# A change to a kernel

A Trainium2 kernel in raw Bass. Each change is traced through the code before it is run; then its result is given, and at the end why.

## The inputs

From the reference program:

~~~python
D_MODEL = 1024
BATCH = 1
SEQ = 1024
DEPTH = 2
DEC_BATCH = 8
DEC_SEQ = 1
PAST_LEN = 1024
PAGE_SIZE = 128
S5_WIDTH = D_MODEL // 2
S5_GROUP = 16
S5_GROUPS = S5_WIDTH // S5_GROUP
S5_STATE = 64
MLSTM_WIDTH = D_MODEL - S5_WIDTH
MLSTM_HEAD_DIM = 128
MLSTM_HEADS = MLSTM_WIDTH // MLSTM_HEAD_DIM
MLSTM_CHUNK = 64
ATT_HEAD_DIM = 128
ATT_HEADS = D_MODEL // ATT_HEAD_DIM
ATT_KV_HEADS = 2
ATT_GROUP = ATT_HEADS // ATT_KV_HEADS
ATT_WIDTH = ATT_HEADS * ATT_HEAD_DIM
IDX_HEADS = 8
IDX_DIM = 64
TOPK_MAX = 256
Q_BLOCK = 128
D_FF = 4 * D_MODEL
EPS = 1e-6
IN0_SIZES = (S5_WIDTH, MLSTM_WIDTH, MLSTM_WIDTH, MLSTM_WIDTH, MLSTM_WIDTH, MLSTM_HEADS, MLSTM_HEADS)
IN1_SIZES = (ATT_WIDTH, ATT_KV_HEADS * ATT_HEAD_DIM, ATT_KV_HEADS * ATT_HEAD_DIM, IDX_HEADS * IDX_DIM, IDX_DIM, IDX_HEADS)
IN0_WIDTH = sum(IN0_SIZES)
IN1_WIDTH = sum(IN1_SIZES)
kernel_name = "hybrid_s5_mlstm_dsa_decoder_step"
~~~

The reference program's inputs, by name, type and shape:

~~~text
x_prompt: float32 [1, 1024, 1024]
x_sample: float32 [8, 1, 1024]
state_s5_re: float32 [8, 32, 64]
state_s5_im: float32 [8, 32, 64]
state_mlstm_c: float32 [8, 4, 128, 128]
state_mlstm_n: float32 [8, 4, 128]
state_mlstm_m: float32 [8, 4]
cache_k: float32 [80, 128, 2, 128]
cache_v: float32 [80, 128, 2, 128]
cache_kidx: float32 [80, 128, 64]
page_table: int32 [8, 8]
norm_mix: float32 [2, 1024]
norm_mlp: float32 [2, 1024]
norm_final: float32 [1024]
w_in0: float32 [1024, 2568]
s5_lam_re: float32 [32, 64]
s5_lam_im: float32 [32, 64]
s5_log_dt: float32 [32]
s5_b_re: float32 [32, 64, 16]
s5_b_im: float32 [32, 64, 16]
s5_c_re: float32 [32, 16, 64]
s5_c_im: float32 [32, 16, 64]
s5_d: float32 [512]
w_glu: float32 [512, 512]
b_glu: float32 [512]
b_igate: float32 [4]
b_fgate: float32 [4]
w_out0: float32 [1024, 1024]
w_in1: float32 [1024, 2120]
w_out1: float32 [1024, 1024]
w_up: float32 [2, 1024, 4096]
w_down: float32 [2, 4096, 1024]
~~~

## The kernel

This version passes the check below. Parts that the changes do not touch are left out, as marked.

~~~python
import math
from contextlib import ExitStack
import concourse.bass as bass
import concourse.mybir as mybir
F32 = mybir.dt.float32
F32R = mybir.dt.float32r
I32 = mybir.dt.int32
ALU = mybir.AluOpType
ACT = mybir.ActivationFunctionType
AX_X = mybir.AxisListType.X
P = 128
D = 1024
KT = D // P
T = 1024
B = 8
# ... lines 16 to 18 left out
TB = T // P
# ... lines 20 to 23 left out
GC = 16
# ... lines 25 to 32 left out
DH = 128
# ... lines 34 to 39 left out
IDIM = 64
TOPK = 256
PAGE = 128
PAGES = 8
PAST = PAGE * PAGES
SB = B * PAGES
# ... lines 46 to 48 left out
        self.sem = ctx.enter_context(nc.semaphore(name))
        self.base = 0
    def at(self, n):
        return n + self.base
    def passed(self, n):
        self.base += n
# ... lines 55 to 59 left out
        self.ins, self.outs = ins, outs
        def sb(name, shape, dt=F32):
# ... lines 62 to 66 left out
        self.mark = sb("mark", [P, 4])
# ... lines 68 to 76 left out
        self.ps = [self.ps_pair[b // 2][:, (b % 2) * 512:(b % 2) * 512 + 512] for b in range(8)]
# ... lines 78 to 99 left out
        self.pe_a = signal("pe_a")
        self.pe_b = signal("pe_b")
        self.pe_c = signal("pe_c")
        self.pe_d = signal("pe_d")
        self.act_a = signal("act_a")
        self.act_b = signal("act_b")
        self.act_c = signal("act_c")
        self.act_d = signal("act_d")
        self.dve_a = signal("dve_a")
        self.dve_b = signal("dve_b")
        self.dve_c = signal("dve_c")
# ... lines 111 to 137 left out
    def tile(self, stack, name, shape, side="left"):
# ... lines 139 to 198 left out
def phase_load_x(m):
# ... lines 200 to 203 left out
    with nc.Block() as block:
# ... lines 205 to 211 left out
        def _(pool):
# ... lines 213 to 216 left out
            nc.gpsimd.affine_select(out=m.ident[:], in_=m.ident[:], compare_op=ALU.not_equal, fill=1.0,
                                    base=0, pattern=[[-1, P]], channel_multiplier=1).then_inc(m.consts_set.sem, 1)
        @block.tensor
        def _(pe):
# ... lines 221 to 235 left out
            nc.tensor.transpose(m.ps[6][:, 0:48], m.vec_rows[:], m.ident[0:48, 0:48]).then_inc(m.pe_b.sem, 1)
        @block.scalar
        def _(act):
# ... lines 239 to 243 left out
            for k in range(KT):
# ... lines 245 to 247 left out
                nc.scalar.copy(m.resid[:, k, T:N], b[2][:, 0:B]).then_inc(m.evac_a.sem, 1)
        @block.vector
        def _(dve):
# ... lines 251 to 256 left out
            dve.wait_ge(m.pe_b.sem, m.pe_b.at(1))
# ... lines 258 to 268 left out
def load_unit(sp, m, slot, j, src, raw=None):
# ... lines 270 to 276 left out
def split_unit(pool, m, slot, j, raw=None):
# ... lines 278 to 292 left out
def unit_matmuls(pe, m, slot, j, x_hi, x_lo, ready=None):
# ... lines 294 to 299 left out
        last = product_parts(m.nc, banks, m.w_hi[:, slot, k, :], m.w_lo[:, slot, k, :], x_hi[:, k], x_lo[:, k],
                             k == 0, k == KT - 1)
# ... lines 302 to 315 left out
def norm_dve(dve, m, gain):
    nc = m.nc
    for k in range(KT):
        dve.wait_ge(m.tiles_ready.sem, m.tiles_ready.at(k + 1))
        nc.vector.scalar_tensor_tensor(parts(m.x_lo[:, k, :]), m.resid[:, k, :], gain[:, k:k + 1], m.x_hi[:, k, :],
                                       ALU.mult, ALU.subtract).then_inc(m.lo_ready.sem, 1)
# ... lines 322 to 327 left out
        ins = nc.vector.tensor_scalar(m.inv_rms[:, token_cols(c)], m.ps[6 + c % 2][:, 0:CH], 1.0 / D, EPS, ALU.mult, ALU.add)
# ... lines 329 to 361 left out
        self.at = 0
    def take(self, *shape, parts=P):
        n = math.prod(shape)
        ap = self.flat[0:parts, self.at:self.at + n]
        self.at += n
        assert self.at <= self.flat.shape[1], self.at
        names = "abcd"[:len(shape)]
        spec = " ".join(names)
        return ap if len(shape) == 1 else ap.rearrange(f"p ({spec}) -> p {spec}", **dict(zip(names[1:], shape[1:])))
# ... lines 371 to 379 left out
    at = a.at
# ... lines 381 to 413 left out
    s.sign = early.take(1)
# ... lines 415 to 418 left out
    at = {}
# ... lines 420 to 427 left out
    for b, slot in enumerate(((11, 6), (12, 1), (12, 6), (13, 3), (15, 5), (16, 0), (16, 4), (17, 1))):
        put(*slot, "swap_in", b)
    for b, slot in enumerate(((12, 3), (13, 0), (13, 5), (14, 0), (16, 2), (16, 7), (17, 4), (17, 7))):
        put(*slot, "swap_out", b)
    for i, slot in enumerate(((14, 4), (14, 6), (15, 0), (15, 1), (15, 2), (17, 2), (17, 5), (17, 6), (18, 1), (18, 4),
                              (18, 6))):
# ... lines 434 to 438 left out
    for slot in sorted(at):
        order += at[slot]
    return at, order, {task: n for n, task in enumerate(order)}
def phase_in0(m):
# ... lines 443 to 458 left out
    def done(eng, *task):
        eng.wait_ge(m.side_done.sem, m.side_done.at(side_no[task] + 1))
    def free(*task):
        return m.side_free[side_no[task] % 2].sem
    def freed(eng, n):
        f = m.side_free[n % 2]
        eng.wait_ge(f.sem, f.at(n // 2 + 1))
# ... lines 466 to 470 left out
    with nc.Block() as block:
# ... lines 472 to 634 left out
        def _(act):
# ... lines 636 to 640 left out
            nc.scalar.activation(s.tmp[:, 0, :], s.tmp[:, 0, :], ACT.Exp).then_inc(m.act_b.sem, 1)
            act.wait_ge(m.dve_c.sem, m.dve_c.at(1))
# ... lines 643 to 645 left out
            def load_u():
# ... lines 647 to 649 left out
                for step in range(SC):
                    rows = slice(P - GC * step - GC, P - GC * step)
                    act.dma_start(s.u[rows, :, 0:NC], by_channel[:, :, NC * step:NC * step + NC]).then_inc(m.u_in.sem, 16)
                act.dma_start(s.u[P - GC:P, :, NC + 1:YW], by_channel[:, :, T:N]).then_inc(m.u_in.sem, 16)
                act.dma_start(s.u[0:GC, :, YW:UW], by_channel[:, :, T:N]).then_inc(m.u_in.sem, 16)
            def et(i):
                done(act, "et", i)
                nc.scalar.copy(s.et[:, quad(i)].rearrange("p g n -> p (g n)"), bank("et", i)).then_inc(free("et", i), 1)
# ... lines 658 to 690 left out
            def final(_):
# ... lines 692 to 694 left out
                nc.scalar.copy(fin[:, P:3 * P], out[:, P:3 * P]).then_inc(m.fin_set.sem, 1)
# ... lines 696 to 717 left out
        def _(dve):
# ... lines 719 to 749 left out
            def angles():
# ... lines 751 to 769 left out
                V.tensor_scalar(s.tmp[:, 2:4, :], s.tmp[:, 2:4, :], 3.1415925, -3.1415925, ALU.min, ALU.max
                                ).then_inc(m.dve_c.sem, 1)
            def powers():
                dve.wait_ge(m.act_b.sem, m.act_b.at(1))
# ... lines 774 to 831 left out
            def samples():
                done(dve, "s0", 0)
                rows = bank("s0", 0).rearrange("p (t b g) -> p t b g", t=2, b=B)
# ... lines 835 to 839 left out
                V.tensor_tensor(s.sv, rows[:, 1], over(s.coef[:, 0, :]), ALU.mult).then_inc(free("s0", 0), 1)
# ... lines 841 to 876 left out
            def c_first():
                done(dve, "c", 0)
                done(dve, "c", 1)
                rows = [bank("c", part).rearrange("p (g c) -> p g c", g=G) for part in range(2)]
# ... lines 881 to 886 left out
            def c_quad(i):
                rows = [bank("c", part).rearrange("p (g c) -> p g c", g=G)[:, quad(i)] for part in range(2)]
# ... lines 889 to 1031 left out
    for slot, q in enumerate(m.side_free):
        q.passed(len([n for n in range(len(side_order) - 1) if n % 2 == slot]))
# ... lines 1034 to 1037 left out
def phase_s5_glu(m):
# ... lines 1039 to 1046 left out
    with nc.Block() as block:
# ... lines 1048 to 1055 left out
        def _(dve):
# ... lines 1057 to 1072 left out
            for k in range(4):
                dve.wait_ge(m.act_b.sem, m.act_b.at(k + 1))
# ... lines 1075 to 1079 left out
        def _(act):
            for k in range(4):
                act.wait_ge(m.dve_a.sem, m.dve_a.at(k + 1))
                nc.scalar.activation(inner[:, k], inner[:, k], ACT.Tanh, scale=math.sqrt(2 / math.pi)).then_inc(m.act_a.sem, 1)
            for o in range(4):
                act.wait_ge(m.pe_a.sem, m.pe_a.at(o + 1))
                for c in range(CHUNKS):
                    last = nc.scalar.activation(gated[:, o, token_cols(c)], m.ps[3 * (o % 2) + c][:, 0:CH], ACT.Sigmoid,
                                                bias=m.b_glu[:, o:o + 1])
                last.then_inc(m.act_b.sem, 1)
        @block.tensor
        def _(pe):
            pe.wait_ge(m.dma_b.sem, m.dma_b.at(16))
            for o in range(4):
                if o >= 2:
                    pe.wait_ge(m.act_b.sem, m.act_b.at(o - 1))
# ... lines 1096 to 1112 left out
    s.bias = a.take(2, parts=MH)
# ... lines 1114 to 1144 left out
def phase_ml_gates(m):
    nc = m.nc
    s = ml_tiles(m)
    with nc.Block() as block:
        @block.sync
        def _(sp):
            sp.dma_start(s.bias[:, 0:1], m.ins["b_igate"].rearrange("(h a) -> h a", a=1)).then_inc(m.dma_a.sem, 16)
            sp.dma_start(s.bias[:, 1:2], m.ins["b_fgate"].rearrange("(h a) -> h a", a=1)).then_inc(m.dma_a.sem, 16)
# ... lines 1153 to 1171 left out
        def _(act):
            act.wait_ge(m.dve_a.sem, m.dve_a.at(1))
            nc.scalar.activation(s.tmp, s.tmp, ACT.Exp, scale=-1.0).then_inc(m.act_a.sem, 1)
            act.wait_ge(m.dve_b.sem, m.dve_b.at(1))
            nc.scalar.activation(s.tmp, s.tmp, ACT.Ln).then_inc(m.act_b.sem, 1)
            act.wait_ge(m.dve_c.sem, m.dve_c.at(1))
# ... lines 1178 to 1184 left out
        def _(dve):
# ... lines 1186 to 1195 left out
            dve.wait_ge(m.act_b.sem, m.act_b.at(1))
# ... lines 1197 to 1218 left out
            V.tensor_tensor(chunks(s.mask), chunks(s.ig), s.gap.unsqueeze(2).to_broadcast([MH, NMC, MC]),
                            ALU.add).then_inc(m.dve_c.sem, 1)
            dve.drain()
            V.memset(s.bias[:, 0:1], 0.0).then_inc(m.dve_d.sem, 1)
# ... lines 1223 to 1243 left out
def phase_ml_chunks(m):
    nc = m.nc
    s = m.ml
    scale = DH ** -0.5
# ... lines 1248 to 1250 left out
    with nc.Block() as block:
# ... lines 1252 to 1269 left out
        def _(pe):
            def scores(c, slot, first):
                load = m.dma_b if slot else m.dma_a
                pe.wait_ge(load.sem, load.at((c - slot) * 8 + 16))
                if not first:
                    pe.wait_ge(m.act_a.sem, m.act_a.at(c))
                    pe.wait_ge(m.dve_a.sem, m.dve_a.at(c))
                    pe.wait_ge(m.act_b.sem, m.act_b.at(c))
# ... lines 1278 to 1286 left out
            def combine(c, slot, first):
                pe.wait_ge(m.dve_a.sem, m.dve_a.at(c + 1))
                pe.wait_ge(m.act_b.sem, m.act_b.at(c + 1))
# ... lines 1290 to 1298 left out
                last.then_inc(m.pe_b.sem, 1)
            def turn(c):
                pe.wait_ge(m.dve_c.sem, m.dve_c.at(c + 1))
                for h in range(MH):
                    last = nc.tensor.transpose(m.ps[4 + h][:, W:W + DH], s.h_tok[:, h], m.ident[:])
                last.then_inc(m.pe_c.sem, 1)
# ... lines 1305 to 1320 left out
        def _(act):
            def chunk(c, first):
# ... lines 1323 to 1330 left out
                if not first:
                    act.wait_ge(m.pe_b.sem, m.pe_b.at(c))
# ... lines 1333 to 1337 left out
                last.then_inc(m.act_b.sem, 1)
                act.wait_ge(m.pe_b.sem, m.pe_b.at(c + 1))
# ... lines 1340 to 1348 left out
            nc.scalar.copy(s.n_rows[0:MH, 0], ps_a[0:MH, 0:P]).then_inc(m.act_d.sem, 1)
# ... lines 1350 to 1358 left out
        def _(dve):
            V = nc.vector
            def chunk(c, slot, first):
                dve.wait_ge(m.pe_a.sem, m.pe_a.at(c + 1))
                dve.wait_ge(m.pool_a.sem, m.pool_a.at(c + 1))
                if not first:
                    dve.wait_ge(m.pe_b.sem, m.pe_b.at(c))
                V.scalar_tensor_tensor(s.probs, heads(ps_s), scale, s.decays, ALU.mult, ALU.mult).then_inc(m.dve_a.sem, 1)
# ... lines 1367 to 1385 left out
                if not first:
                    dve.wait_ge(m.pe_c.sem, m.pe_c.at(c))
                V.tensor_tensor(s.h_tok, s.num[:, :, 0:DH], s.den[:, 0].unsqueeze(2).to_broadcast([P, MH, DH]),
                                ALU.mult).then_inc(m.dve_c.sem, 1)
                dve.wait_ge(m.pe_c.sem, m.pe_c.at(c + 1))
# ... lines 1391 to 1407 left out
def phase_ml_samples(m):
    nc = m.nc
    s = m.ml
    scale = DH ** -0.5
# ... lines 1412 to 1418 left out
    with nc.Block() as block:
        @block.sync
        def _(sp):
# ... lines 1422 to 1433 left out
            sp.wait_ge(m.act_b.sem, m.act_b.at(1))
# ... lines 1435 to 1437 left out
        def _(pe):
# ... lines 1439 to 1445 left out
            nc.tensor.matmul(m.ps[3][:, 0:MH * B], m.ones[:], s.prod.rearrange("p h b -> p (h b)"),
                             start=True, stop=True).then_inc(m.pe_b.sem, 1)
            def spread(b, slot, first):
                pe.wait_ge(m.dve_a.sem, m.dve_a.at(b + 1))
                if not first:
                    pe.wait_ge(m.dve_c.sem, m.dve_c.at(b - 1))
                nc.tensor.matmul(m.ps[4 + slot][:], m.ones[0:B, :], flat(v_one[slot]), start=True, stop=True
                                 ).then_inc(m.pe_c.sem, 1)
            def apply(b, slot):
                pe.wait_ge(m.dve_c.sem, m.dve_c.at(b + 1))
# ... lines 1456 to 1469 left out
        def _(act):
            def decayed(b, slot):
# ... lines 1472 to 1477 left out
                act.wait_ge(m.dve_c.sem, m.dve_c.at(b + 1))
# ... lines 1479 to 1485 left out
            act.wait_ge(m.pe_b.sem, m.pe_b.at(1))
            nc.scalar.copy(s.n_rows[0:B * MH, 1], m.ps[2][0:B * MH, 0:P]).then_inc(m.act_b.sem, 1)
        @block.vector
        def _(dve):
# ... lines 1490 to 1500 left out
            dve.wait_ge(m.pe_b.sem, m.pe_b.at(1))
# ... lines 1502 to 1511 left out
            def update(b, slot, last_pair):
                dve.wait_ge(m.pe_c.sem, m.pe_c.at(b + 1))
# ... lines 1514 to 1517 left out
                last.then_inc(m.dve_c.sem, 1)
# ... lines 1519 to 1544 left out
def phase_out(m, w_name):
# ... lines 1546 to 1549 left out
    with nc.Block() as block:
        @block.scalar
        def _(act):
            for k in range(KT):
                nc.scalar.copy(parts(x_hi[:, k]), m.normed[:, k]).then_inc(m.tiles_ready.sem, 1)
# ... lines 1555 to 1597 left out
        last = nc.vector.tensor_tensor(x, m.ps[3 * slot + c][:, 0:CH], x, ALU.add)
    last.then_inc(m.set_free.sem, 1)
def phase_mlp(m, layer):
# ... lines 1601 to 1605 left out
    with nc.Block() as block:
# ... lines 1607 to 1645 left out
        def _(act):
            norm_act(act, m, m.g_mlp[layer])
            norm_root(act, m)
            with act.Fori(0, FF_GROUPS * KT // 2) as i:
                for slot in range(2):
# ... lines 1651 to 1655 left out
                    nc.scalar.copy(parts(x), m.relu[slot]).then_inc(m.act_a.sem, 1)
        @block.vector
        def _(dve):
            norm_dve(dve, m, m.g_mlp[layer])
            dve.wait_ge(m.inv_done.sem, m.inv_done.at(1))
            def low_part(g, j, slot):
                u = j * 2 + slot
                dve.wait_ge(m.act_a.sem, m.act_a.at(g * KT + u + 1))
                nc.vector.tensor_tensor(flat(parts(m.h_lo[:, bass.ds(u, 1), :])), m.relu[slot],
                                        flat(m.h_hi[:, bass.ds(u, 1), :]), ALU.subtract).then_inc(m.dve_b.sem, 1)
            def rectify(g, j, slot, first=False):
# ... lines 1667 to 1675 left out
                nc.vector.memset(m.mark[:], 0.0).then_inc(m.set_free.sem, 1)
            def group(g, first):
                for slot in range(2):
                    rectify(g, 0, slot, first)
                with dve.Fori(1, KT // 2) as j:
# ... lines 1681 to 1685 left out
                with dve.Fori(0, KT // 2) as j:
# ... lines 1687 to 1689 left out
            with dve.Fori(1, FF_GROUPS) as g:
# ... lines 1691 to 1696 left out
def phase_final(m):
# ... lines 1698 to 1704 left out
    n_out = TB + 1
    with nc.Block() as block:
        @block.sync
        def _(sp):
            sp.dma_start(g_row, m.ins["norm_final"].partition_broadcast(P)).then_inc(m.dma_a.sem, 16)
            for t in range(n_out):
                sp.wait_ge(m.dve_b.sem, m.dve_b.at(t + 1))
                out = m.dma_c if t % 2 else m.dma_b
                if t < TB:
# ... lines 1714 to 1719 left out
        def _(pe):
            for t in range(n_out):
                n = P if t < TB else B
# ... lines 1723 to 1729 left out
        def _(act):
            for t in range(n_out):
                n = P if t < TB else B
# ... lines 1733 to 1736 left out
                for half in range(2):
                    last = nc.scalar.activation(sq[0:n, 512 * half:512 * half + 512], m.ps[2 * (t % 2) + half][0:n, :],
                                                ACT.Square, accum_out=st[0:n, half:half + 1])
                last.then_inc(m.act_a.sem, 1)
                act.wait_ge(m.dve_a.sem, m.dve_a.at(t + 1))
                nc.scalar.activation(st[0:n, 3:4], st[0:n, 2:3], ACT.Sqrt).then_inc(m.act_b.sem, 1)
        @block.vector
        def _(dve):
            V = nc.vector
            for t in range(n_out):
                n = P if t < TB else B
# ... lines 1748 to 1758 left out
                dve.wait_ge(m.act_b.sem, m.act_b.at(t + 1))
# ... lines 1760 to 1767 left out
    for x in (m.pe_a, m.act_a, m.act_b, m.dve_a, m.dve_b):
        x.passed(n_out)
QT, KT1, VT1, QIT, KI, KI2 = 0, 8, 10, 12, 16, 17
def score_width(i):
    return P * (i + 1)
def l1_tiles(m):
    s = m.l1 = Tiles()
    c = Carver(m.hidden[:])
    s.v_tok = c.take(TB, KVH * DH)
    s.score = [c.take(score_width(i)) for i in range(TB)]
    x = Carver(m.s5_small[:])
    s.w_tok = x.take(TB, IH)
    s.qi_s = x.take(B, 2, IH)
    s.w_s = x.take(B, parts=IH)
    s.table = x.take(B * PAGES, parts=1).bitcast(I32)
# ... lines 1783 to 1792 stand in the diff
    s.stat = x.take(16)
    s.page_score = x.take(PAGE + 1, parts=SB)
    s.last_row = x.take(B, parts=SB)
    s.pad = x.take(1, parts=SB)
    s.same = x.take(B, PAGES, parts=SB)
    s.before = x.take(B, PAGES, parts=SB)
    s.new_logit = x.take(B, AH)
    w = Carver(m.wts[:, 0])
    s.s_logit = w.take(PAGES, B, AH)
    s.rel = w.take(B, PAGES, IH)
    w = Carver(m.wts[:, 1])
    s.w_row = w.take(B, IH, parts=IH)
    s.w_all = w.take(B, IH)
# ... lines 1806 to 1809 left out
    s.last_val = w.take(B, parts=SB)
# ... lines 1811 to 1818 left out
def phase_in1(m):
# ... lines 1820 to 1824 left out
    with nc.Block() as block:
        @block.gpsimd
        def _(pool):
# ... lines 1828 to 1831 left out
            with pool.Fori(1, units // 2) as j:
# ... lines 1833 to 1835 left out
        def _(sp):
# ... lines 1837 to 1844 left out
            with sp.Fori(1, units // 2) as j:
# ... lines 1846 to 1849 left out
        def _(pe):
            norm_first_units(pe, m)
            with pe.Fori(1, units // 2) as j:
# ... lines 1853 to 1865 left out
        def _(dve):
            norm_dve(dve, m, m.g_mix[1])
            dve.wait_ge(m.inv_done.sem, m.inv_done.at(1))
            with dve.Fori(0, units // 2) as j:
# ... lines 1870 to 1886 left out
def phase_rows(m):
# ... lines 1888 to 1891 left out
    k_rows = r.take(TB, KVH * DH)
    ki_rows = r.take(TB, IDIM)
    smp = r.take(2 * KVH * DH + IDIM, parts=B)
    x = m.proj
    n_blocks = TB + 1
    with nc.Block() as block:
        @block.tensor
        def _(pe):
            for t in range(n_blocks):
                n = P if t < TB else B
# ... lines 1902 to 1910 left out
        def _(dve):
            V = nc.vector
            for t in range(TB):
# ... lines 1914 to 1931 left out
        def _(act):
            for t in range(TB):
                act.wait_ge(m.pe_a.sem, m.pe_a.at(t + 1))
                nc.scalar.copy(s.v_tok[:, t], m.ps[2 * (t % 2) + 1][:, 0:KVH * DH]).then_inc(m.act_a.sem, 1)
            act.wait_ge(m.pe_a.sem, m.pe_a.at(n_blocks))
            nc.scalar.copy(smp[:, KVH * DH:2 * KVH * DH], m.ps[1][0:B, 0:KVH * DH]).then_inc(m.act_b.sem, 1)
# ... lines 1938 to 1958 left out
        def _(sp):
            sp.dma_start(s.table, m.ins["page_table"].rearrange("(a b) j -> a (b j)", a=1)).then_inc(m.dma_a.sem, 16)
            sp.wait_ge(m.dve_a.sem, m.dve_a.at(TB))
            sp.dma_start(m.outs["p_k"].rearrange("b (t p) h d -> p (b t) (h d)", p=P), k_rows).then_inc(m.stored.sem, 16)
            sp.dma_start(m.outs["p_kidx"].rearrange("b (t p) d -> p (b t) d", p=P), ki_rows).then_inc(m.stored.sem, 16)
            sp.wait_ge(m.act_a.sem, m.act_a.at(TB))
            sp.dma_start(m.outs["p_v"].rearrange("b (t p) h d -> p (b t) (h d)", p=P), s.v_tok).then_inc(m.stored.sem, 16)
            sp.wait_ge(m.dve_b.sem, m.dve_b.at(1))
            sp.wait_ge(m.act_b.sem, m.act_b.at(1))
# ... lines 1968 to 1980 left out
def phase_index(m):
# ... lines 1982 to 1988 left out
    keys_t = [c.take(PAGES // 2, PAGE) for _ in range(B)]
# ... lines 1990 to 1992 left out
    first, gap = 3, 5
    with nc.Block() as block:
# ... lines 1995 to 2002 left out
        def _(pe):
            def prompt(n):
# ... lines 2005 to 2008 left out
                rows = slice(IDIM * half, IDIM * half + IDIM)
                for c in range(0, w, 512):
                    e = min(w, c + 512)
                    last = nc.tensor.matmul(m.ps[2 * (n % 3) + c // 512][:, 0:e - c], x[rows, QIT + h // 2, i * P:(i + 1) * P],
                                            x[rows, KI2 if half else KI, c:e], start=True, stop=True)
                last.then_inc(m.pe_a.sem, 1)
            def weights_and_new():
                pe.wait_ge(m.dve_b.sem, m.dve_b.at(1))
                nc.tensor.matmul(turned[:, 0:SB], m.ones[0:IH, :], s.w_row.rearrange("p b h -> p (b h)"), start=True, stop=True)
                nc.tensor.matmul(turned[:, SB:2 * SB], m.ones[0:IDIM, :], s.qk_new.rearrange("p b h -> p (b h)"),
                                 start=True, stop=True).then_inc(m.pe_b.sem, 1)
            def turn_keys(b):
                pe.wait_ge(m.page_in[b].sem, m.page_in[b].at(16 * PAGES))
                if b == 0:
                    pe.wait_ge(m.dve_c.sem, m.dve_c.at(1))
# ... lines 2024 to 2028 left out
                last.then_inc(m.pe_c.sem, 1)
            def key_logits(b):
                pe.wait_ge(m.dve_d.sem, m.dve_d.at(b + 1))
                for j in range(0, PAGES, 2):
                    at = (b * PAGES + j) * IH
                    last = nc.tensor.matmul(logits[:, at:at + 2 * IH], keys_t[b][:, j // 2],
                                            s.qi_s[:, b].rearrange("p a h -> p (a h)"), start=True, stop=True)
                last.then_inc(m.pe_d.sem, 1)
            for n in range(len(steps)):
# ... lines 2038 to 2042 left out
                if n >= first + 3 and (n - first - 3) % gap == 0 and (n - first - 3) // gap < B:
                    key_logits((n - first - 3) // gap)
            pe.wait_ge(m.dve_e.sem, m.dve_e.at(1))
            nc.tensor.transpose(turned[0:SB, 0:PAGE], s.tok_score.rearrange("p b j -> p (b j)"), m.ident[:]
                                ).then_inc(m.pe_b.sem, 1)
# ... lines 2048 to 2059 left out
        def _(dve):
# ... lines 2061 to 2066 left out
            def weights_and_new():
                dve.wait_ge(m.pe_b.sem, m.pe_b.at(1))
                V.tensor_copy(s.w_all.rearrange("p b h -> p (b h)"), turned[:, 0:SB])
                V.tensor_copy(s.new_idx.rearrange("p b h -> p (b h)"), turned[:, SB:2 * SB]).then_inc(m.dve_c.sem, 1)
# ... lines 2071 to 2074 left out
                V.reduce_sum(s.new_score, s.new_idx, AX_X)
                V.reduce_sum(s.pad, s.last_row, AX_X)
                V.drain()
                V.tensor_scalar(s.pad, s.pad, -NEG, NEG, ALU.mult, ALU.add)
                V.tensor_tensor(s.last_val, s.new_score[0:SB], s.last_row, ALU.mult)
                V.drain()
                V.reduce_sum(s.page_score[:, PAGE:PAGE + 1], s.last_val, AX_X)
                V.drain()
                V.tensor_tensor(s.page_score[:, PAGE:PAGE + 1], s.page_score[:, PAGE:PAGE + 1], s.pad, ALU.add)
            def keep_keys(b):
                dve.wait_ge(m.pe_c.sem, m.pe_c.at(b + 1))
                V.tensor_copy(keys_t[b].rearrange("p j k -> p (j k)"), turned).then_inc(m.dve_d.sem, 1)
# ... lines 2087 to 2106 left out
            V.reduce_sum(s.tok_score.rearrange("p b j -> p (b j)"), s.rel.rearrange("p b j h -> p (b j) h"), AX_X
                         ).then_inc(m.dve_e.sem, 1)
            dve.wait_ge(m.pe_b.sem, m.pe_b.at(2))
            V.tensor_copy(s.page_score[:, 0:PAGE], turned[0:SB, 0:PAGE])
        @block.gpsimd
        def _(pool):
            for i in range(2, TB):
                pool.wait_ge(m.dve_a.sem, m.dve_a.at(IH * (i - 1)))
                diag = s.score[i][:, i * P:(i + 1) * P]
                nc.gpsimd.affine_select(out=diag, in_=diag, compare_op=ALU.is_ge, fill=NEG, base=0,
# ... lines 2117 to 2120 left out
    for q in (m.pe_c, m.pe_d, m.dve_d):
        q.passed(B)
    for q in (m.dve_b, m.dve_c, m.dve_e):
        q.passed(1)
    m.pe_b.passed(2)
    for q in m.page_in:
        q.passed(16 * PAGES)
def phase_topk(m):
    nc = m.nc
    s = m.l1
    r = Carver(m.resid[:])
    sets = [(0, s.page_score, SB)] + [(i, s.score[i], P) for i in range(2, TB)]
    by_act = (3, 4, 5)
    marks = [r.take(x.shape[1]) for _, x, _ in sets]
# ... lines 2135 to 2147 stand in the diff
            for b in range(B):
                for j in range(PAGES):
                    page = sp.value_load(s.table[0:1, b * PAGES + j:b * PAGES + j + 1], min_val=0, max_val=n_pages - 1)
                    if j == 0 and b >= 2:
                        sp.wait_ge(m.pe_b.sem, m.pe_b.at(KVH * (b - 1)))
                    sp.dma_start(k_pages[b % 2][:, j], m.ins["cache_k"][bass.ds(page, 1)].rearrange("a p h d -> p (a h d)")
                                 ).then_inc(m.page_in[b].sem, 16)
        @block.tensor
        def _(pe):
            def turn_keys(t):
                b, g = tasks[t]
                if g == 0:
                    pe.wait_ge(m.page_in[b].sem, m.page_in[b].at(16 * PAGES))
                if t >= 2:
                    pe.wait_ge(m.dve_c.sem, m.dve_c.at(t - 1))
                    pe.wait_ge(m.act_b.sem, m.act_b.at(t - 1))
                for j in range(PAGES):
                    last = nc.tensor.transpose(m.ps_pair[t % 2][:, j * PAGE:(j + 1) * PAGE],
                                               k_pages[b % 2][:, j, g * DH:(g + 1) * DH], m.ident[:])
                last.then_inc(m.pe_b.sem, 1)
            def key_logits(t):
                b, g = tasks[t]
                pe.wait_ge(m.dve_c.sem, m.dve_c.at(t + 1))
                pe.wait_ge(m.act_b.sem, m.act_b.at(t + 1))
                for j in range(PAGES):
                    at = (j * B + b) * AH + g * AG
                    last = nc.tensor.matmul(s_bank[:, at:at + AG], keys_t[t % 2][:, j], s.q_s[:, b, g * AG:(g + 1) * AG],
                                            start=True, stop=True)
# ... lines 2176 to 2191 stand in the diff
            pe.wait_ge(m.dve_e.sem, m.dve_e.at(1))
            nc.tensor.transpose(news[:, SB:2 * SB], s.page_score[:, 0:PAGE], m.ident[0:SB, 0:SB])
            nc.tensor.matmul(news[:, 2 * SB:2 * SB + B], m.ones[0:SB, :], s.last_val, start=True, stop=True
# ... lines 2195 to 2305 stand in the diff
                tau, cnt, need = s.tau[0:n, i:i + 1], s.cnt[0:n, i:i + 1], s.need[0:n, i:i + 1]
                V.tensor_scalar(junk[0:n, 0:w], x, tau, 0.0, ALU.is_gt, ALU.add, accum_out=cnt)
                if i:
                    V.tensor_scalar(equal[0:n, 0:w], x, tau, None, ALU.is_equal)
                    V.drain()
                    V.tensor_scalar(need, cnt, -1.0, float(TOPK), ALU.mult, ALU.add)
# ... lines 2312 to 2318 stand in the diff
                V.tensor_tensor_scan(rank[0:n, 0:w], equal[0:n, 0:w], equal[0:n, 0:w], 0.0, ALU.add, ALU.max)
                V.drain()
                V.scalar_tensor_tensor(rank[0:n, 0:w], rank[0:n, 0:w], need, equal[0:n, 0:w], ALU.is_le, ALU.mult)
                V.drain()
                V.tensor_tensor(rank[0:n, 0:w], rank[0:n, 0:w], junk[0:n, 0:w], ALU.add)
                V.drain()
                V.tensor_scalar(x, rank[0:n, 0:w], -NEG, NEG, ALU.mult, ALU.add)
                V.drain()
                if i == 0:
                    V.tensor_scalar(s.last_val, s.last_row, x[:, PAGE:PAGE + 1], None, ALU.mult).then_inc(m.dve_e.sem, 1)
            dve.wait_ge(m.pe_d.sem, m.pe_d.at(1))
            V.tensor_copy(s.mask_t.rearrange("p b j -> p (b j)"), news[:, SB:2 * SB])
            V.tensor_copy(s.mask_new, news[:, 2 * SB:2 * SB + B])
            V.tensor_copy(s.new_logit.rearrange("p b h -> p (b h)"), news[:, 0:SB])
            dve.wait_ge(m.pe_c.sem, m.pe_c.at(2 * B))
            V.drain()
            V.tensor_tensor(s.s_logit, s_bank[:].rearrange("p (j b h) -> p j b h", j=PAGES, b=B),
# ... lines 2336 to 2344 stand in the diff
        q.passed(1)
    for q in m.page_in:
        q.passed(16 * PAGES)
def phase_attend(m):
    nc = m.nc
    s = m.l1
    scale = DH ** -0.5
    r = Carver(m.resid[:])
    q = [r.take(P) for _ in range(2)]
    masked = [r.take(T) for _ in range(2)]
    probs_t = r.take(TB, P)
    o_tok = [r.take(DH) for _ in range(2)]
    ps_s = [m.ps_pair[0], m.ps_pair[1]]
# ... lines 2358 to 2361 left out
    with nc.Block() as block:
        n_units = TB * AH
        @block.sync
        def _(sp):
# ... lines 2366 to 2370 left out
            for i in range(TB):
# ... lines 2372 to 2374 left out
                with sp.Fori(1 if i == 0 else 0, AH // 2) as j:
# ... lines 2376 to 2378 left out
        def _(pe):
# ... lines 2380 to 2390 left out
            def turn_probs(n, slot, i, first):
                pe.wait_ge(m.act_a.sem, m.act_a.at(n + 1))
                if not first:
                    pe.wait_ge(m.act_b.sem, m.act_b.at(n))
# ... lines 2395 to 2397 left out
                last.then_inc(m.pe_b.sem, 1)
            def values(n, g, i, first):
                pe.wait_ge(m.act_b.sem, m.act_b.at(n + 1))
                pe.wait_ge(m.dve_b.sem, m.dve_b.at(n + 1))
                if not first:
                    pe.wait_ge(m.dve_c.sem, m.dve_c.at(n))
# ... lines 2404 to 2406 left out
                last.then_inc(m.pe_c.sem, 1)
            def turn(n, slot, first):
                pe.wait_ge(m.dve_c.sem, m.dve_c.at(n + 1))
# ... lines 2410 to 2412 left out
            for i in range(TB):
# ... lines 2414 to 2424 left out
                with pe.Fori(1, AH // 2 - 1) as j:
# ... lines 2426 to 2437 left out
        def _(dve):
            V = nc.vector
            def mask(n, slot, i, first):
# ... lines 2441 to 2443 left out
                V.memset(m.mark[:, 0:1], 0.0)
                if not first:
                    dve.wait_ge(m.pe_b.sem, m.pe_b.at(n - 1))
                V.memset(m.mark[:, 1:2], 0.0)
                V.tensor_tensor_reduce(masked[slot][:, 0:w], ps_s[slot][:, 0:w], s.score[i], 1.0, -3e38, ALU.add, ALU.max,
                                       st[:, a:a + 1])
                V.drain()
                V.tensor_scalar(st[:, a + 1:a + 2], st[:, a:a + 1], -scale, None, ALU.mult).then_inc(m.dve_a.sem, 1)
            def copy_t(n, slot, i):
                half = (i + 1) // 2
                dve.wait_ge(m.pe_b.sem, m.pe_b.at(n + 1))
                V.memset(m.mark[:, 2:3], 0.0)
                ins = V.tensor_copy(probs_t[:, 0:half].rearrange("p a n -> p (a n)"), ps_t[:, 0:half * P]) if half else \
                    V.memset(m.mark[:, 3:4], 0.0)
                ins.then_inc(m.dve_b.sem, 1)
            def norm(n, slot):
# ... lines 2460 to 2462 left out
                dve.wait_ge(m.pe_c.sem, m.pe_c.at(n + 1))
                V.tensor_scalar(o_tok[slot], ps_o[:, 0:DH], st[:, a + 3:a + 4], None, ALU.mult).then_inc(m.dve_c.sem, 1)
            for i in range(TB):
# ... lines 2466 to 2479 left out
        def _(act):
            def exps(n, slot, i):
# ... lines 2482 to 2484 left out
                nc.scalar.activation(masked[slot][:, 0:w], masked[slot][:, 0:w], ACT.Exp, bias=st[:, a + 1:a + 2],
                                     scale=scale, accum_out=st[:, a + 2:a + 3]).then_inc(m.act_a.sem, 1)
            def rest(n, h, slot, i):
                half = (i + 1) // 2
                act.wait_ge(m.pe_b.sem, m.pe_b.at(n + 1))
                act.wait_ge(m.dve_b.sem, m.dve_b.at(n + 1))
                nc.scalar.copy(probs_t[:, half:i + 1].rearrange("p a n -> p (a n)"), ps_t[:, half * P:(i + 1) * P]
                               ).then_inc(m.act_b.sem, 1)
                act.wait_ge(m.pe_d.sem, m.pe_d.at(n + 1))
                nc.scalar.copy(flat(m.normed[:, bass.ds(h, 1), i * P:(i + 1) * P]), ps_ot[:, 0:P]).then_inc(m.act_c.sem, 1)
# ... lines 2495 to 2509 left out
def phase_attend_samples(m):
    nc = m.nc
    s = m.l1
    scale = DH ** -0.5
# ... lines 2514 to 2527 left out
    with nc.Block() as block:
# ... lines 2529 to 2533 left out
        def _(dve):
            V = nc.vector
            V.tensor_reduce(flat3(s.top), s.s_logit.rearrange("p j b h -> p (b h) j"), AX_X, ALU.max).then_inc(m.dve_a.sem, 1)
# ... lines 2537 to 2544 left out
            V.tensor_tensor(s.new_p, s.new_logit, s.top, ALU.subtract).then_inc(m.dve_b.sem, 1)
            dve.wait_ge(m.act_a.sem, m.act_a.at(1))
            V.reduce_sum(flat3(s.total), s.s_logit.rearrange("p j b h -> p (b h) j"), AX_X).then_inc(m.dve_a.sem, 1)
# ... lines 2548 to 2552 left out
            V.tensor_tensor(by_j, by_j, flat3(s.total).unsqueeze(1).to_broadcast([P, PAGES, BH]), ALU.mult).then_inc(m.dve_c.sem, 1)
# ... lines 2554 to 2560 left out
            dve.wait_ge(m.pe_b.sem, m.pe_b.at(B))
# ... lines 2562 to 2564 left out
        def _(act):
# ... lines 2566 to 2568 left out
            nc.scalar.activation(flat3(s.new_p), flat3(s.new_p), ACT.Exp, scale=scale).then_inc(m.act_a.sem, 1)
# ... lines 2570 to 2572 left out
        def _(pe):
# ... lines 2574 to 2579 left out
            pe.wait_ge(m.dve_c.sem, m.dve_c.at(1))
            for b in range(B):
# ... lines 2582 to 2587 left out
                last.then_inc(m.pe_b.sem, 1)
# ... lines 2589 to 2627 left out
    arrays, ins, outs = {}, {}, {}
# ... lines 2629 to 2631 left out
        ins[name] = nc.dram_tensor(f"in_{name}", a.shape, _mybir.dt.from_np(a.dtype), kind="ExternalInput").ap()
    for name, shape in _OUTS:
# ... lines 2634 to 2637 left out
~~~

## The check

Each version is built for the chip and then run in the instruction-level simulator with its race detector on. The run must end, and the outputs must be finite and agree with the reference within bounds. A version can fail by a data race, a semaphore race, a deadlock, NaN or inf, wrong values, a read of memory that it has not written, or a refusal by the build. The simulator fills memory that was never written with NaN and refuses most reads of bytes that still belong to an earlier tile.

## Change 1, to the kernel above

~~~diff
--- before.py
+++ after.py
@@ -1783,10 +1783,10 @@
     s.q_s = x.take(B, AH)
     s.cand = x.take(TB)
     s.cnt = x.take(TB)
-    s.prefix = x.take(TB).bitcast(I32)
-    s.key = x.take(TB).bitcast(I32)
-    s.flip = x.take(TB).bitcast(I32)
-    s.bit = x.take(TB).bitcast(I32)
+    s.base = x.take(TB).bitcast(I32)
+    s.keep = x.take(TB).bitcast(I32)
+    s.sign = x.take(TB)
+    s.after = x.take(TB)
     s.tau = x.take(TB)
     s.need = x.take(TB)
     s.limit = x.take(TB)
@@ -2135,13 +2135,22 @@
     junk = r.take(T)
     equal = r.take(T)
     rank = marks[-1]
-    SIGN = -2 ** 31
     c = Carver(m.normed[:])
     k_pages = [c.take(PAGES, KVH * DH) for _ in range(2)]
     keys_t = [c.take(PAGES, PAGE) for _ in range(2)]
     tasks = [(b, g) for b in range(B) for g in range(KVH)]
     s_bank, counts, news = m.ps[4], m.ps[5], m.ps[6]
     n_pages = m.ins["cache_k"].shape[0]
+    BITS = 31
+    def copy_keys(eng, t):
+        slot = t % 2
+        eng.wait_ge(m.pe_b.sem, m.pe_b.at(t + 1))
+        if t >= 2:
+            eng.wait_ge(m.pe_c.sem, m.pe_c.at(t - 1))
+        if eng is nc.scalar:
+            nc.scalar.copy(keys_t[slot][:, 4:8].rearrange("p j k -> p (j k)"), m.ps[2 * slot + 1][:]).then_inc(m.act_b.sem, 1)
+        else:
+            nc.vector.tensor_copy(keys_t[slot][:, 0:4].rearrange("p j k -> p (j k)"), m.ps[2 * slot][:]).then_inc(m.dve_c.sem, 1)
     with nc.Block() as block:
         @block.sync
         def _(sp):
@@ -2176,16 +2185,17 @@
                 last.then_inc(m.pe_c.sem, 1)
             pe.wait_ge(m.dve_d.sem, m.dve_d.at(1))
             nc.tensor.matmul(news[:, 0:SB], m.ones[:], s.new_logit.rearrange("p b h -> p (b h)"), start=True, stop=True)
-            for step in range(32):
-                if step % 2 == 0:
+            for step in range(-1, BITS):
+                if step >= 0 and step % 2 == 0:
                     turn_keys(step // 2)
                 elif step > 1:
                     key_logits(step // 2 - 1)
-                pe.wait_ge(m.dve_b.sem, m.dve_b.at(step + 1))
+                pe.wait_ge(m.dve_b.sem, m.dve_b.at(step + 2))
                 nc.tensor.matmul(counts[0:SB, 0:1], s.same.rearrange("p b j -> p (b j)"), s.cnt[0:SB, 0:1],
                                  start=True, stop=True).then_inc(m.pe_a.sem, 1)
+            key_logits(2 * B - 2)
             key_logits(2 * B - 1)
-            pe.wait_ge(m.dve_b.sem, m.dve_b.at(33))
+            pe.wait_ge(m.dve_b.sem, m.dve_b.at(BITS + 2))
             nc.tensor.matmul(counts[0:SB, 0:1], s.same.rearrange("p b j -> p (b j)"), s.cnt[0:SB, 0:1], start=True, stop=True)
             nc.tensor.matmul(counts[0:SB, 1:2], s.before.rearrange("p b j -> p (b j)"), s.cnt[0:SB, 1:2],
                              start=True, stop=True).then_inc(m.pe_a.sem, 1)
@@ -2195,111 +2205,101 @@
                              ).then_inc(m.pe_d.sem, 1)
         @block.scalar
         def _(act):
-            def four(i, first):
-                for quarter in range(4):
-                    act.wait_ge(m.dve_a.sem, m.dve_a.at(i * 4 + quarter + 1))
-                    for mark, (n, x, rows) in zip(marks, sets):
-                        if n in by_act:
-                            last = nc.scalar.activation(mark, x, ACT.Sign, bias=s.cand[:, n:n + 1], scale=-1.0,
-                                                        accum_out=s.cnt[:, n:n + 1])
-                    last.then_inc(m.act_a.sem, 1)
-                    if quarter % 2:
-                        slot = quarter // 2
-                        act.wait_ge(m.pe_b.sem, m.pe_b.at(i * 2 + slot + 1))
-                        if not first:
-                            act.wait_ge(m.pe_c.sem, m.pe_c.at(i * 2 + slot - 1))
-                        nc.scalar.copy(keys_t[slot][:, 4:8].rearrange("p j k -> p (j k)"), m.ps[2 * slot + 1][:]
-                                       ).then_inc(m.act_b.sem, 1)
-            four(0, True)
-            with act.Fori(1, 8) as i:
-                four(i, False)
+            for step in range(BITS):
+                act.wait_ge(m.dve_a.sem, m.dve_a.at(step + 1))
+                for mark, (n, x, rows) in zip(marks, sets):
+                    if n in by_act:
+                        last = nc.scalar.activation(mark, x, ACT.Sign, bias=s.cand[:, n:n + 1], scale=-1.0,
+                                                    accum_out=s.cnt[:, n:n + 1])
+                last.then_inc(m.act_a.sem, 1)
+                if step % 2:
+                    copy_keys(act, step // 2)
+            copy_keys(act, 2 * B - 1)
         @block.vector
         def _(dve):
             V = nc.vector
-            V.memset(s.prefix, 0)
-            V.memset(s.bit, SIGN)
             V.memset(s.cnt, 0.0)
+            V.memset(s.cand, 0.0)
             V.memset(s.need, 0.0)
+            V.memset(s.keep, 0)
+            V.memset(s.limit, 0.0)
             for g in range(KVH):
                 ins = V.tensor_tensor(s.new_logit[:, :, g * AG:(g + 1) * AG], s.q_s[:, :, g * AG:(g + 1) * AG],
                                       m.proj[:, KT1 + g, T:N].unsqueeze(2).to_broadcast([P, B, AG]), ALU.mult)
             ins.then_inc(m.dve_d.sem, 1)
-            V.memset(s.limit, 0.0)
-            V.drain()
+            V.drain()
+            width = lambda i, x: x.shape[1] if i else PAGES * x.shape[1]
             for i, x, n in sets:
-                w = x.shape[1] if i else PAGES * x.shape[1]
-                V.memset(s.limit[:, i:i + 1], w - 2 * TOPK + 0.5 if i in by_act else w - TOPK + 0.5)
-            V.drain()
-            def search(step):
-                V.tensor_tensor(s.key, s.prefix, s.bit, ALU.bitwise_or)
-                V.drain()
-                V.tensor_scalar(s.flip, s.key, 31, -1, ALU.arith_shift_right, ALU.bitwise_xor)
-                V.drain()
-                V.tensor_scalar(s.flip, s.flip, SIGN, None, ALU.bitwise_or)
-                V.drain()
-                V.tensor_tensor(s.cand.bitcast(I32), s.key, s.flip, ALU.bitwise_xor).then_inc(m.dve_a.sem, 1)
-                V.drain()
+                V.memset(s.limit[:, i:i + 1], width(i, x) - TOPK + 0.5)
+            V.drain()
+            def count(i, mark, x, n):
+                V.tensor_scalar(mark[0:n], x, s.cand[0:n, i:i + 1], 0.0, ALU.is_lt, ALU.add, accum_out=s.cnt[0:n, i:i + 1])
+                if i == 0:
+                    V.drain().then_inc(m.dve_b.sem, 1)
+            for mark, (i, x, n) in zip(marks, sets):
+                count(i, mark, x, n)
+            V.drain()
+            dve.wait_ge(m.pe_a.sem, m.pe_a.at(1))
+            V.tensor_copy(s.cnt[0:SB, 0:1], counts[0:SB, 0:1])
+            V.drain()
+            V.tensor_tensor(s.need, s.cnt, s.limit, ALU.is_gt)
+            V.tensor_scalar(s.after, s.limit, -1.0, TOPK - 0.5, ALU.mult, ALU.add)
+            V.drain()
+            V.tensor_scalar(s.sign, s.need, -2.0, 1.0, ALU.mult, ALU.add)
+            V.tensor_tensor(s.after, s.after, s.need, ALU.mult)
+            V.drain()
+            V.tensor_tensor(s.limit, s.limit, s.after, ALU.add)
+            for i, x, n in sets:
+                V.tensor_scalar(x, x, s.sign[0:n, i:i + 1], None, ALU.mult)
+            V.drain()
+            V.tensor_copy(s.after, s.limit)
+            V.memset(s.cand.bitcast(I32), 1 << (BITS - 1))
+            V.memset(s.base, 1 << (BITS - 2))
+            V.drain()
+            for i, x, n in sets:
+                if i in by_act:
+                    V.tensor_scalar(s.after[:, i:i + 1], s.limit[:, i:i + 1], 2.0, -0.5 - width(i, x), ALU.mult, ALU.add)
+            V.drain().then_inc(m.dve_a.sem, 1)
+            for step in range(BITS):
+                k = BITS - 1 - step
                 for mark, (i, x, n) in zip(marks, sets):
                     if i not in by_act:
-                        V.tensor_scalar(mark[0:n], x, s.cand[0:n, i:i + 1], 0.0, ALU.is_lt, ALU.add,
-                                        accum_out=s.cnt[0:n, i:i + 1])
-                        if i == 0:
-                            V.drain().then_inc(m.dve_b.sem, 1)
+                        count(i, mark, x, n)
+                if step >= 1:
+                    clear, bit = ~(1 << k), (1 << (k - 1) if k else 0)
+                    V.tensor_scalar(s.base, s.cand.bitcast(I32), clear, bit, ALU.bitwise_and, ALU.bitwise_or)
                 V.drain()
                 dve.wait_ge(m.act_a.sem, m.act_a.at(step + 1))
-                dve.wait_ge(m.pe_a.sem, m.pe_a.at(step + 1))
-                V.tensor_tensor(s.need[:, 1:TB], s.cnt[:, 1:TB], s.limit[:, 1:TB], ALU.subtract)
-                V.tensor_tensor(s.need[0:SB, 0:1], counts[0:SB, 0:1], s.limit[0:SB, 0:1], ALU.subtract)
+                V.tensor_tensor(s.keep[:, 1:TB], s.cnt[:, 1:TB], s.after[:, 1:TB], ALU.is_le)
+                dve.wait_ge(m.pe_a.sem, m.pe_a.at(step + 2))
+                V.tensor_tensor(s.keep[0:SB, 0:1], counts[0:SB, 0:1], s.after[0:SB, 0:1], ALU.is_le)
                 V.drain()
-                V.tensor_scalar(s.flip, s.need, 0.0, -1.0, ALU.is_le, ALU.mult)
+                ins = V.scalar_tensor_tensor(s.cand.bitcast(I32), s.keep, k, s.base, ALU.logical_shift_left, ALU.bitwise_or)
+                if step < BITS - 1:
+                    ins.then_inc(m.dve_a.sem, 1)
                 V.drain()
-                V.tensor_tensor(s.key, s.flip, s.bit, ALU.bitwise_and)
-                V.drain()
-                V.tensor_tensor(s.prefix, s.prefix, s.key, ALU.bitwise_or)
-                V.tensor_scalar(s.flip, s.bit, 1, None, ALU.logical_shift_right)
-                V.drain()
-                V.tensor_copy(s.bit, s.flip)
-                V.drain()
-            def four(i, first):
-                for quarter in range(4):
-                    search(i * 4 + quarter)
-                    if quarter % 2:
-                        slot = quarter // 2
-                        dve.wait_ge(m.pe_b.sem, m.pe_b.at(i * 2 + slot + 1))
-                        if not first:
-                            dve.wait_ge(m.pe_c.sem, m.pe_c.at(i * 2 + slot - 1))
-                        V.tensor_copy(keys_t[slot][:, 0:4].rearrange("p j k -> p (j k)"), m.ps[2 * slot][:]
-                                      ).then_inc(m.dve_c.sem, 1)
-            four(0, True)
-            with dve.Fori(1, 8) as i:
-                four(i, False)
-            V.tensor_scalar(s.flip, s.prefix, 31, -1, ALU.arith_shift_right, ALU.bitwise_xor)
-            V.drain()
-            V.tensor_scalar(s.flip, s.flip, SIGN, None, ALU.bitwise_or)
-            V.drain()
-            V.tensor_tensor(s.tau.bitcast(I32), s.prefix, s.flip, ALU.bitwise_xor)
+                if step % 2:
+                    copy_keys(dve, step // 2)
+            copy_keys(dve, 2 * B - 1)
+            V.scalar_tensor_tensor(s.after, s.cand, 0.75 * 2.0 ** -23, s.cand, ALU.mult, ALU.add)
             V.memset(s.cnt, 0.0)
-            V.memset(s.cand, 0.0)
             V.drain()
             for mark, (i, x, n) in zip(marks, sets):
                 if i in by_act:
-                    w = x.shape[1]
-                    tau = s.tau[:, i:i + 1]
-                    V.tensor_scalar(mark, x, tau, 0.0, ALU.is_gt, ALU.add, accum_out=s.cnt[:, i:i + 1])
-                    V.tensor_scalar(junk[:, 0:w], x, tau, -3e38, ALU.is_le, ALU.mult)
-                    V.drain()
-                    V.scalar_tensor_tensor(junk[:, 0:w], x, -1.0, junk[:, 0:w], ALU.mult, ALU.add)
-                    V.drain()
-                    V.reduce_max(s.cand[:, i:i + 1], junk[:, 0:w], AX_X)
-                    V.drain()
-            V.tensor_scalar(s.need, s.cand, -1.0, None, ALU.mult)
-            V.tensor_scalar(s.flip, s.cnt, TOPK - 0.5, -1.0, ALU.is_ge, ALU.mult)
-            V.drain()
-            V.tensor_tensor(s.key, s.tau.bitcast(I32), s.need.bitcast(I32), ALU.bitwise_xor)
-            V.drain()
-            V.tensor_tensor(s.key, s.key, s.flip, ALU.bitwise_and)
-            V.drain()
-            V.tensor_tensor(s.tau.bitcast(I32), s.tau.bitcast(I32), s.key, ALU.bitwise_xor)
+                    V.tensor_scalar(mark, x, s.after[:, i:i + 1], 0.0, ALU.is_lt, ALU.add, accum_out=s.cnt[:, i:i + 1])
+            V.tensor_copy(s.tau, s.cand)
+            V.drain()
+            V.tensor_tensor(s.need, s.cnt, s.limit, ALU.is_le)
+            V.tensor_tensor(s.after, s.after, s.cand, ALU.subtract)
+            V.drain()
+            V.tensor_tensor(s.after, s.after, s.need, ALU.mult)
+            for i, x, n in sets:
+                V.tensor_scalar(x, x, s.sign[0:n, i:i + 1], None, ALU.mult)
+            V.drain()
+            for i in by_act:
+                V.tensor_tensor(s.tau[:, i:i + 1], s.cand[:, i:i + 1], s.after[:, i:i + 1], ALU.add)
+            V.drain()
+            V.tensor_tensor(s.tau, s.tau, s.sign, ALU.mult)
             V.drain()
             for i, x, n in sets:
                 w = x.shape[1]
@@ -2312,7 +2312,7 @@
                 else:
                     V.tensor_scalar(equal[0:n, 0:w], x, tau, 0.0, ALU.is_equal, ALU.add, accum_out=s.cnt[0:n, 1:2])
                     V.drain().then_inc(m.dve_b.sem, 1)
-                    dve.wait_ge(m.pe_a.sem, m.pe_a.at(33))
+                    dve.wait_ge(m.pe_a.sem, m.pe_a.at(BITS + 2))
                     V.tensor_scalar(need, counts[0:SB, 0:1], -1.0, float(TOPK), ALU.mult, ALU.add)
                     V.drain()
                     V.tensor_tensor(need, need, counts[0:SB, 1:2], ALU.subtract)
@@ -2336,9 +2336,9 @@
                             s.mask_t.rearrange("p b j -> p j b").unsqueeze(3).to_broadcast([P, PAGES, B, AH]), ALU.add)
             V.tensor_tensor(s.new_logit, s.new_logit, s.mask_new.unsqueeze(2).to_broadcast([P, B, AH]), ALU.add)
     for q in (m.dve_a, m.act_a):
-        q.passed(32)
+        q.passed(BITS)
     for q in (m.dve_b, m.pe_a):
-        q.passed(33)
+        q.passed(BITS + 2)
     for q in (m.pe_b, m.pe_c, m.dve_c, m.act_b):
         q.passed(2 * B)
     for q in (m.dve_d, m.dve_e, m.pe_d):
~~~

### Trace

1. The hunks, in order.
- `l1_tiles`: four `take(TB)` fields `prefix, key, flip, bit` become `base, keep` (int32) and `sign, after` (fp32). The size is the same.
- `phase_topk` head: `SIGN` goes; `BITS = 31` and `copy_keys(eng, t)` come in, touching `keys_t`, ps[0..3], pe_b, pe_c, act_b, dve_c.
- PE: `range(-1, BITS)`, dve_b waits shifted by one, an extra `key_logits(2 * B - 2)`, final wait `BITS + 2`.
- ACT: the dynamic loop becomes 31 unrolled steps plus a final copy.
- DVE: sign test, negation of `x`, 31-bit search in `cand`, one-ulp correction, negation back.
- pe_a wait `BITS + 2`; `passed` counts 31 and 33.

2. Space: four fields of 8 words replace four of 8 words, so every later offset in `s5_small` is unchanged. The printed uses of the old names are all removed. Each new one gets a write before its first read: `keep` by `V.memset(s.keep, 0)`, `base` by `V.memset(s.base, 1 << (BITS - 2))`, `sign` and `after` by `tensor_scalar`.

3. Counts of dve_b and pe_a. The opening `count` for i = 0 brings dve_b to 1, steps 0..30 bring it to 32, and the `equal` drain to 33. PE waits `step + 2`: 1 at step -1, 2 at 0, 17 at 15, 32 at 30, then 33. PE increments pe_a 32 times, then once more. DVE waits 1, then 2..32, then 33. `passed(BITS + 2)` is 33. This closes.

4. Counts of dve_a and act_a. The drain before the loop gives dve_a 1; steps 0..29 give 30 more because of `if step < BITS - 1`. The total is 31 and ACT waits 1..31. ACT increments act_a 31 times. `passed(BITS)` matches.

5. Keys pipeline, a possible cycle? PE turns key t at step 2t and does logits t at step 2t+3. Steps: 0 turn 0; 1 nothing; 2 turn 1; 3 logits 0; 16 turn 8; 29 logits 13; 30 turn 15; then logits 14 and 15. ACT and DVE copy t at step 2t+1 (t = 0..14), and 15 after the loop. Copy 8 at step 17 needs pe_b 9 (PE step 16) and pe_c 7 (logits 6, PE step 15). PE turn 8 needs dve_c 7 and act_b 7, met by copy 6 at step 13. Logits 15 need copy 15, which waits pe_c 14 (logits 13). No cycle is found; each counter ends at 16 = `2 * B`.

6. Are `keys_t` and the banks reused safely? Copy t overwrites slot t%2 only after pe_c t-1, that is logits t-2. Turn t overwrites `ps_pair[t % 2]` after both copies of t-2. ACT reads bank `2 * slot + 1` and DVE bank `2 * slot`, never the same bank. `counts` is ps[5], and DVE reads it after pe_a, before the next dve_b releases PE. The PSUM rule by bank is kept.

7. `if eng is nc.scalar` depends on the block handing over the very object that `nc.scalar` yields. The printed lines do not settle this object identity. The verdict does not rest on it.

8. Shared `cnt`, `cand`, `x`. ACT reads `cand[:, n]` and `x` after dve_a step+1; DVE rewrites `cand` after `dve.wait_ge(m.act_a.sem, m.act_a.at(step + 1))`. The negation back follows act_a 31. The opening counts write ACT's marks and cnt columns, but dve_a 1 comes only after that drain. PE's read of `cnt[0:SB, 0:1]` is complete at pe_a before DVE rewrites it. Same-engine dependent pairs on DVE have drains between them: `sign`/`after`, `limit`, `after` again, and inside each step base, keep, cand. No race.

9. Search arithmetic. Positive case: limit = w - 256 + 0.5, the largest t with count(x < t) at most w - 256. Negative case: `after` = (-limit + 255.5) * 1, so limit becomes 255.5, correct for the 256th smallest of -x. Bits: step 0 tests 1<<30 with base 1<<29. Step 1 has k = 29, base = cand & ~(1<<29) | 1<<28, new cand = keep<<29 | base. Step 30 has k = 0, bit = 0. The prefix is built correctly.

10. ACT's Sign sum is 2L + E - w. The bound 2*limit - 0.5 - w gives w - 511.5 in the positive case, equal to the old `w - 2 * TOPK + 0.5`. A candidate exactly on the wanted value may be rejected, leaving it one ulp low. The correction adds m * 0.75 ulp with m in [1, 2), from 0.75 to below 1.5 ulp, which rounds to one ulp. The count against `limit` then decides. For used columns the result is right.

11. Integer forms: `scalar_tensor_tensor(cand I32, keep, k, base, logical_shift_left, bitwise_or)` has int32 inputs and output, a new instruction for bit operations here. The Trainium skill's page on DVE scalar operands and raw-bit mode says bit-vector mode passes immediates as raw patterns and logical shifts are exact. Whether the builder encodes integer k so for this instruction is not printed. The memset values are powers of two, exact in fp32.

12. What about columns not in `sets`? Column 1 has no set (0, then 2..7). `cnt[:, 1]` is 0.0 from the memset, `limit[:, 1]` is 0.0. The sign test gives need = 0 > 0 = 0 and after = 255.5 * 0 = 0, so `after[:, 1]` stays 0 through `tensor_copy(s.after, s.limit)`. In every step `s.keep[:, 1:TB]` covers column 1, and 0 <= 0 is true, so keep = 1.

13. Column 1 by hand: 0x40000000, 0x60000000, 0x70000000, and so on; 0x7F800000 (inf) once the bits down to 23 are set, 0x7FC00000 (NaN) one step later, and 0x7FFFFFFF at the end. These are int32 writes. The old search also made 0x7FFFFFFF here: prefix all ones, xor with 0x80000000. Did the old code read it as a float? Its whole-tile operations on `tau` and `cand` were bitwise, through `.bitcast(I32)`, and `cand` was reset by memset before the fp32 multiply. Its other float reads of `tau` and `cand` took only columns `i` in `sets`.

14. New code after the loop: `V.scalar_tensor_tensor(s.after, s.cand, 0.75 * 2.0 ** -23, s.cand, ALU.mult, ALU.add)` reads all eight columns as fp32 with no reset. Column 1 gives NaN * c + NaN = NaN, written in fp32 on all 128 partitions. `V.tensor_copy(s.tau, s.cand)`, the subtraction, the product with `need` and `tau * sign` carry it on. No output uses `tau[:, 1]`, so final values would be clean, yet a NaN arises on the way in a float result.

15. Column 0, partitions 64..127: keep is 0 from the memset, since only `[0:SB, 0:1]` is written; cand ends at 0. That part is finite, leaving column 1 the only one affected.

16. Weighing: semaphores, banks and the selection arithmetic close. The finding certain on every schedule is the NaN of column 1, first in float form at the `scalar_tensor_tensor` into `s.after`. The forecast is a stop for a non-finite value there; the remaining doubt is whether the check objects to a NaN in an unused column, with the immediate of the shift and the identity test as lesser risks.

Verdict before the run: it produces NaN or inf (chance of passing: 35 in 100).

### Result

The version produced NaN or inf.

~~~text
NonfiniteError: s5_small1 has 128 nan elements, 12.5%
~~~

## Trying a fix

Steps 12 to 14 found it: 128 elements are column 1 over 128 partitions, and 12.5% is one of eight columns of `s.cand`, carved from `s5_small`. A repair can make the search reject that column; a bound of -1.0 keeps `cand` finite throughout.

~~~diff
--- before.py
+++ after.py
@@ -2260,4 +2260,5 @@
                 if i in by_act:
                     V.tensor_scalar(s.after[:, i:i + 1], s.limit[:, i:i + 1], 2.0, -0.5 - width(i, x), ALU.mult, ALU.add)
+            V.memset(s.after[:, 1:2], -1.0)
             V.drain().then_inc(m.dve_a.sem, 1)
             for step in range(BITS):
~~~

Column 1 now compares 0 <= -1.0 at every step, so `keep` is 0 and `cand` ends at 0; `after` and `tau` follow as 0. The memset lies between two drains, touches no column in `sets` and changes no semaphore count or space. Remaining risk is a fault hidden behind the stop: the one-ulp correction, the negation back, or the final selection. The arithmetic for these closes, which outweighs that risk. Chance of passing: 85 in 100.

The patched version passed the check.

The pass confirms that column 1 was the only stop in this check; the patched version was not run on a chip. The patch cures the fault: the search rejects every bit in that column, so the NaN pattern is never formed. It costs one memset and gives up no part of the change. Resetting column 1 of `s.cand` after the search, with a drain before the fp32 multiply, would serve too.

## Why change 1 failed

The rule, finite values even in unused columns that fp32 arithmetic reads, comes from the message. In the printed code only the `sets` columns of `cand` and `tau` reach a mask or output, so only the checker objects; a chip is not run. The old search was protected because it used the whole tiles bitwise and reset `cand` before fp32 arithmetic.

The trace in hindsight. The forecast was right, by the right cause; steps 12 to 14 decided it. Recounting gives 0x7F800000 after step 6 of the search, 0x7FC00000 after step 7 and 0x7FFFFFFF at the end, as written. The result settles the doubt in step 16 of the trace whether a NaN in an unused column counts. Steps 7 and 11 of the trace left the identity test and the integer shift immediate to unseen builder behaviour; the failing run reached a non-finite check, and the patched version keeps both lines and passes, so neither fails this check.

To carry over. When a bit-pattern search is rewritten so that whole-tile fp32 arithmetic reads its result, trace the columns that no set fills: a comparison of 0 with 0 can build a NaN there.
